# A change to a kernel

A Trainium2 kernel in Tile. Each change is traced through the code before it is run; then its result is given, and at the end why.

## The inputs

From the reference program:

~~~python
D_MODEL = 1024
BATCH = 1
SEQ = 1024
DEPTH = 1
N_META = 16
BLOCK = 128
HEAD_DIM = 64
ROPE_THETA = 10000.0
EPS = 1e-6
NEG_INF = -1e30
SA_HEADS = 8
SA_KV_HEADS = 1
TOPK_MAX = 256
IDX_HEADS = 4
IDX_DIM = 64
SW_HEADS = 8
SW_KV_HEADS = 2
WINDOW = 128
D_FF = 2816
IN_SIZES = (
    SA_HEADS * HEAD_DIM,
    SA_KV_HEADS * HEAD_DIM,
    SA_KV_HEADS * HEAD_DIM,
    IDX_HEADS * IDX_DIM,
    IDX_DIM,
    IDX_HEADS,
    SW_HEADS * HEAD_DIM,
    SW_KV_HEADS * HEAD_DIM,
    SW_KV_HEADS * HEAD_DIM,
    D_MODEL,
    D_MODEL,
)
IN_WIDTH = int(sum(IN_SIZES))
IN_SPLITS = tuple(int(v) for v in np.cumsum(IN_SIZES)[:-1])
kernel_name = "hybrid_dsa_swa_sink_macaron_meta"
_drawn_inputs = setup_inputs
def setup_inputs(seed: int = 0) -> dict:
    key = jax.random.key(seed)
    ks = jax.random.split(key, 20)
    f32 = jnp.float32
    nrm = lambda k, shape, fan_in: jax.random.normal(k, shape, f32) * (fan_in ** -0.5)
    gain = lambda k, shape: 1.0 + 0.01 * jax.random.normal(k, shape, f32)
    L = DEPTH
    return {
        "x": jax.random.normal(ks[0], (BATCH, SEQ, D_MODEL), f32),
        "meta_tokens": jax.random.normal(ks[1], (N_META, D_MODEL), f32),
        "norm_ffn1": gain(ks[2], (L, D_MODEL)),
        "w_ffn1_gate": nrm(ks[3], (L, D_MODEL, D_FF), D_MODEL),
        "w_ffn1_up": nrm(ks[4], (L, D_MODEL, D_FF), D_MODEL),
        "w_ffn1_down": nrm(ks[5], (L, D_FF, D_MODEL), D_FF),
        "norm_mix": gain(ks[6], (L, D_MODEL)),
        "w_in": nrm(ks[7], (L, D_MODEL, IN_WIDTH), D_MODEL),
        "sinks": 0.5 * jax.random.normal(ks[8], (L, SW_HEADS), f32),
        "w_branch_sparse": nrm(ks[9], (L, SA_HEADS * HEAD_DIM, D_MODEL), SA_HEADS * HEAD_DIM),
        "w_branch_swa": nrm(ks[10], (L, SW_HEADS * HEAD_DIM, D_MODEL), SW_HEADS * HEAD_DIM),
        "w_out": nrm(ks[11], (L, D_MODEL, D_MODEL), D_MODEL),
        "norm_ffn2": gain(ks[12], (L, D_MODEL)),
        "w_ffn2_gate": nrm(ks[13], (L, D_MODEL, D_FF), D_MODEL),
        "w_ffn2_up": nrm(ks[14], (L, D_MODEL, D_FF), D_MODEL),
        "w_ffn2_down": nrm(ks[15], (L, D_FF, D_MODEL), D_FF),
        "norm_final": gain(ks[16], (D_MODEL,)),
    }
def setup_inputs(seed=0):
    import zlib
    import numpy as np
    out = dict(_drawn_inputs(seed))
    spreads = {}
    factors = {'norm_ffn1': 8.0, 'norm_mix': 8.0, 'sinks': 8.0, 'norm_ffn2': 8.0, 'norm_final': 5.712}
    for name, (base, spread) in spreads.items():
        noise = np.random.default_rng([zlib.crc32(name.encode()), seed]).standard_normal(out[name].shape)
        drawn = base * np.exp(spread * noise) if base else spread * noise
        out[name] = __import__('jax').numpy.asarray(drawn.astype(out[name].dtype))
    for name, factor in factors.items():
        out[name] = (out[name] * factor).astype(out[name].dtype)
    return out
~~~

## The kernel

This version passes the check below. Parts that the changes do not touch are left out, as marked.

~~~python
from contextlib import ExitStack
import numpy as np
import concourse.bass as bass
import concourse.tile as tile
from concourse import mybir
from concourse._compat import with_exitstack
F16 = mybir.dt.float16
F32 = mybir.dt.float32
I32 = mybir.dt.int32
U16 = mybir.dt.uint16
AF = mybir.ActivationFunctionType
ALU = mybir.AluOpType
P = 128
D = 1024
KD = D // P
SEQ = 1024
META = 16
T = META + SEQ
DFF = 2816
NF = DFF // P
NB = SEQ // P
HD = 64
TOPK = 256
NEG = -1e30
MARK = -3e38
EPS = 1e-6
WS = 256.0
HS = 0.25
HW = (528, 512)
HS0 = (0, 528, 1040)
SUB_ALL = (((0, 272), (272, 528)), ((0, 512),))
SUB_TOK = (((0, 512),), ((0, 512),))
F_GROUPS = ((0, 4), (4, 8), (8, 12), (12, 16), (16, 22))
def blocks_of(subs):
    out = []
    for c0, c1 in subs:
        if (c1 - c0) % P:
            out.append((c0, c0 + META))
            c0 += META
        while c0 < c1:
            out.append((c0, c0 + P))
            c0 += P
    return out
@with_exitstack
def layer_kernel(ctx: ExitStack, tc: tile.TileContext, xT, gains, wgu1, wd1, win, wvi, wbs, wbw, wout,
                 wgu2, wd2, sinks, rope, m_swa0, m_swa, m_sp0, eye, out):
    nc = tc.nc
    cst = ctx.enter_context(tc.tile_pool(name="cst", bufs=1))
    big = ctx.enter_context(tc.tile_pool(name="big", bufs=1))
    dram = ctx.enter_context(tc.tile_pool(name="dram", bufs=1, space=bass.MemoryType.DRAM))
    ph = {}
    def open_phase(name):
        ph["stack"] = ExitStack()
        ph["sb"] = ph["stack"].enter_context(tc.tile_pool(name="sb" + name, bufs=1))
        ph["ps"] = ph["stack"].enter_context(
            tc.tile_pool(name="ps" + name, bufs=1, space=bass.MemoryType.PSUM))
        ph["mix"] = name == "mix"
    def close_phase():
        ph["stack"].close()
    def hp(shape, dt, name):
        return big.tile(shape, dt, tag="hp", name=name, bufs=37)
    def ntmp(name):
        return big.tile([P, 528], F32, tag="nt", name=name, bufs=2)
    def tmp(shape, dt, name):
        return ph["sb"].tile(shape, dt, tag="t", name=name, bufs=6)
    def atmp(shape, dt, name):
        return ph["sb"].tile(shape, dt, tag="ta", name=name, bufs=2)
    def mcst(shape, dt, name, bufs=1):
        return ph["sb"].tile(shape, dt, tag=name, name=name, bufs=bufs)
    def mmps(name):
        return ph["ps"].tile([P, 512], F32, tag="mm", name=name, bufs=3)
    def qkps(name):
        return ph["ps"].tile([P, 512], F32, tag="qk", name=name, bufs=2)
    def trps(name):
        if not ph["mix"]:
            return ph["ps"].tile([P, ph["S"], 512], F32, tag="w", name=name, bufs=8 // ph["S"])[:, 0, :]
        return ph["ps"].tile([P, 512], F32, tag="tr", name=name, bufs=2)
    def small(w, name):
        pool = cst if name.startswith("n_") else ph["sb"]
        return pool.tile([P, w], F32, tag=name, name=name, bufs=2)
    def ptile(name):
        return ph["sb"].tile([P, T], F32, tag="P", name=name, bufs=3)
    open_phase("ffn1")
    ph["S"] = 2
    h = [[hp([P, HW[x]], F32, "h") for _ in range(KD)] for x in range(2)]
    for x in range(2):
        for k in range(KD):
            nc.sync.dma_start(h[x][k], xT[k][:, HS0[x]:HS0[x + 1]])
    ident = cst.tile([P, P], F32, name="ident")
    nc.sync.dma_start(ident, eye)
    g_all = cst.tile([P, 4, KD], F32, name="g_all")
    nc.sync.dma_start(g_all, gains)
    ones = cst.tile([P, 1], F32, name="ones")
    nc.vector.memset(ones, 1.0)
    def load_raw(src, n):
        st = big.tile([P, 1024], F32, tag="wst", name="wst", bufs=2)
        nc.sync.dma_start(st[:, :n], src)
        return st
    def split_w(sp, st, n):
        nc.scalar.activation(sp[:, 0, :n], st[:, :n], AF.Copy, scale=WS)
        nc.vector.scalar_tensor_tensor(sp[:, 1, :n], st[:, :n], WS, sp[:, 0, :n],
                                       op0=ALU.mult, op1=ALU.subtract)
    def wsp_tile():
        return big.tile([P, 2, 1024], F16, tag="wsp", name="wsp", bufs=4)
    def load_w(src, n):
        st = load_raw(src, n)
        sp = wsp_tile()
        split_w(sp, st, n)
        return sp
    def mm3(ps, w, wcols, xt, xcols, start, stop):
        nc.tensor.matmul(ps, w[:, 0, wcols], xt[:, 0, xcols], start=start, stop=False)
        nc.tensor.matmul(ps, w[:, 0, wcols], xt[:, 1, xcols], start=False, stop=False)
        nc.tensor.matmul(ps, w[:, 1, wcols], xt[:, 0, xcols], start=False, stop=stop)
    def proj(ps, w, u, c0, c1):
        nk = len(u)
        for k in range(nk):
            mm3(ps, w, slice(k * P, (k + 1) * P), u[k], slice(c0, c1), k == 0, k == nk - 1)
    def square_into(k, hk, acc):
        w = hk.shape[1]
        if k == 0:
            nc.scalar.activation(acc[:, :w], hk, AF.Square)
        else:
            sq = ntmp("sq")
            nc.scalar.activation(sq[:, :w], hk, AF.Square)
            nc.vector.tensor_add(acc[:, :w], acc[:, :w], sq[:, :w])
    def new_acc():
        return big.tile([P, 528], F32, tag="acc", name="acc", bufs=2)
    def norm_bcast(acc, subs):
        bl = blocks_of(subs)
        nb = len(bl)
        ps = trps("nsum")
        for j, (b0, _) in enumerate(bl):
            nc.tensor.matmul(ps[:, j:j + 1], acc[:, b0:b0 + P], ones, start=True, stop=True)
        a = small(8, "n_a")
        nc.vector.tensor_scalar(a[:, :nb], ps[:, :nb], 1.0 / D, EPS, op0=ALU.mult, op1=ALU.add)
        r = small(8, "n_r")
        nc.scalar.activation(r[:, :nb], a[:, :nb], AF.Sqrt)
        nc.vector.reciprocal(r[:, :nb], r[:, :nb])
        e = small(8, "n_e")
        nc.vector.tensor_mul(e[:, :nb], r[:, :nb], r[:, :nb])
        nc.vector.tensor_mul(e[:, :nb], e[:, :nb], a[:, :nb])
        nc.vector.tensor_scalar(e[:, :nb], e[:, :nb], -0.5, 1.5, op0=ALU.mult, op1=ALU.add)
        nc.vector.tensor_mul(r[:, :nb], r[:, :nb], e[:, :nb])
        res = []
        for s0, s1 in subs:
            ps = trps("nbc")
            for j, (b0, b1) in enumerate(bl):
                if s0 <= b0 < s1:
                    nc.tensor.matmul(ps[:, b0 - s0:b1 - s0], r[:, j:j + 1].to_broadcast([P, P]),
                                     ident[:, :b1 - b0], start=True, stop=True)
            res.append((s0, s1, ps))
        return res
    def norm_u(acc, hs, gi, subs, keep=False):
        width = hs[0].shape[1]
        u = [hp([P, 2, width], F16, "u") for _ in range(KD)]
        rb = hp([P, width], F32, "rb") if keep else None
        for s0, s1, ps in norm_bcast(acc, subs):
            w = s1 - s0
            for k in range(KD):
                t = ntmp("un")
                nc.vector.scalar_tensor_tensor(t[:, :w], hs[k][:, s0:s1], g_all[:, gi, k:k + 1], ps[:, :w],
                                               op0=ALU.mult, op1=ALU.mult)
                nc.scalar.activation(u[k][:, 0, s0:s1], t[:, :w], AF.Copy)
                nc.vector.tensor_sub(u[k][:, 1, s0:s1], t[:, :w], u[k][:, 0, s0:s1])
            if keep:
                nc.scalar.activation(rb[:, s0:s1], ps[:, :w], AF.Copy)
        return (u, rb) if keep else u
    def fpage(shape, dt, name):
        return ph["sb"].tile(shape, dt, tag="fp", name=name, bufs=22)
    def ftmp(name):
        return ph["sb"].tile([P, 528], F32, tag="ft", name=name, bufs=10)
    def wide(name):
        return ph["ps"].tile([P, ph["S"], 512], F32, tag="w", name=name, bufs=8 // ph["S"])
    def ffn(u, rb, hs, gi, wgu, wd, other_half, half_done):
        S = ph["S"]
        wa = hs[0][0].shape[1] // S
        wb = 512 // S
        va = lambda t: t[:, :S * wa].rearrange("p (s w) -> p s w", s=S)
        vb = lambda t: t[:, :512].rearrange("p (s w) -> p s w", s=S)
        def split_x(dst, src):
            nc.scalar.activation(dst[:, 0, :], src, AF.Copy)
            nc.vector.tensor_sub(dst[:, 1, :], src, dst[:, 0, :])
        def new_hid(x):
            made[0] += 1
            return (fpage if made[0] <= 6 else hp)([P, 2, hs[x][0].shape[1]], F16, "hid")
        made = [0]
        def halves_of(x):
            if x == 0:
                return [(s, s * wa, (s + 1) * wa) for s in range(S)]
            return [(0, 0, 512)]
        def plain(ps, w, tiles, x):
            for s, c0, c1 in halves_of(x):
                proj(ps[:, s, :c1 - c0], w, tiles, c0, c1)
        def pview(ps, x):
            return ps[:, :, :wa] if x == 0 else ps[:, 0:1, :512]
        def tview(t, x):
            return va(t) if x == 0 else t[:, None, :512]
        def plain_pair(f):
            ws = [load_w(wgu[2 * f + i], 1024) for i in range(4)]
            vals = [None] * 4
            for x in range(2):
                if x == 1:
                    other_half()
                for i in range(2):
                    pg = wide("pg")
                    plain(pg, ws[2 * i], u[x], x)
                    s = ftmp("silu")
                    nc.scalar.activation(tview(s, x), pview(pg, x), AF.Silu, scale=1.0 / WS)
                    pu = wide("pu")
                    plain(pu, ws[2 * i + 1], u[x], x)
                    nc.vector.scalar_tensor_tensor(tview(s, x), pview(pu, x), HS / WS, tview(s, x),
                                                   op0=ALU.mult, op1=ALU.mult)
                    vals[2 * i + x] = s
            return vals
        def combine(a1, b1, a2, b2):
            t1 = ftmp("t1")
            nc.gpsimd.tensor_sub(vb(t1), vb(b1), va(a1)[:, :, :wb])
            nc.gpsimd.tensor_sub(vb(b1), vb(b2), vb(b1))
            nc.gpsimd.tensor_sub(va(a1)[:, :, :wb], vb(b2), vb(t1))
            nc.gpsimd.tensor_sub(va(a2), va(a2), va(a1))
            return t1, a1, b1, a2
        WT = (512, S * wa, 512, S * wa)
        def make_t():
            res = [[], [], [], []]
            for i in range(4):
                tiles = [ftmp("tu") for _ in range(4)]
                for t, x, k in zip(tiles, (0, 1, 0, 1), (i, i, i + 4, i + 4)):
                    n = hs[x][k].shape[1]
                    nc.vector.scalar_tensor_tensor(t[:, :n], hs[x][k], g_all[:, gi, k:k + 1], rb[x],
                                                   op0=ALU.mult, op1=ALU.mult)
                for lst, t, n in zip(res, combine(*tiles), WT):
                    dst = fpage([P, 2, n], F16, "tb")
                    split_x(dst, t[:, :n])
                    lst.append(dst)
            return res
        def product(ps, w, off, tiles, stride, n, start, stop):
            nk = len(tiles)
            for k in range(nk):
                wc = slice(off + k * P, off + (k + 1) * P)
                for j, (a, y) in enumerate(((0, 0), (0, 1), (1, 0))):
                    for s in range(S):
                        nc.tensor.matmul(ps[:, s, :n], w[:, a, wc], tiles[k][:, y, s * stride:s * stride + n],
                                         start=start and k == 0 and j == 0, stop=stop and k == nk - 1 and j == 2,
                                         skip_group_check=True)
        def sums(s1, s2, s3, s4, a11, a12, a21, a22):
            nc.vector.tensor_add(s1, a21, a22)
            nc.vector.tensor_sub(s2, s1, a11)
            nc.vector.tensor_sub(s3, a11, a21)
            nc.vector.tensor_sub(s4, a12, s2)
        def wide_weights(src1, src2):
            r1 = load_raw(src1, 1024)
            r2 = load_raw(src2, 1024)
            x1 = wsp_tile()
            split_w(x1, r1, 1024)
            sa = ph["sb"].tile([P, 1024], F32, tag="wS", name="sa", bufs=2)
            sb = ph["sb"].tile([P, 1024], F32, tag="wS", name="sb", bufs=2)
            lo, hi = slice(0, 512), slice(512, 1024)
            sums(sb[:, lo], sa[:, lo], sa[:, hi], sb[:, hi], r1[:, lo], r1[:, hi], r2[:, lo], r2[:, hi])
            x2 = wsp_tile()
            split_w(x2, sa, 1024)
            x3 = ph["sb"].tile([P, 2, 1024], F16, tag="ws", name="x3", bufs=2)
            split_w(x3, sb, 1024)
            x4 = ph["sb"].tile([P, 2, 512], F16, tag="w4", name="x4", bufs=2)
            split_w(x4, r2[:, hi], 512)
            return (x1, 0), (x1, 512), (x2, 0), (x2, 512), (x3, 0), (x3, 512), (x4, 0)
        def joint_weights(src, hn):
            r = load_raw(src, 4 * hn)
            q = [slice(i * hn, (i + 1) * hn) for i in range(4)]
            sa = ph["sb"].tile([P, 1024], F32, tag="wS", name="sa", bufs=2)
            sums(sa[:, q[2]], sa[:, q[0]], sa[:, q[1]], sa[:, q[3]], r[:, q[0]], r[:, q[1]], r[:, q[3]], r[:, q[2]])
            x1 = wsp_tile()
            split_w(x1, r, 3 * hn)
            x2 = wsp_tile()
            split_w(x2, sa, 4 * hn)
            return (x1, 0), (x1, hn), (x2, 0), (x2, hn), (x2, 2 * hn), (x2, 3 * hn), (x1, 2 * hn)
        def fast(weights, blocks):
            a11, a12, s2, s3, s1, s4, a22 = weights
            b11, b21, b22, t1, t2, t3, t4 = blocks
            pa, pb = wide("pa"), wide("pb")
            product(pa, *a11, b11, wa, wa, True, True)
            yield "p1", pa[:, :, :wa]
            product(pb, *s2, t2, wa, wa, True, True)
            yield "p6", pb[:, :, :wa]
            pc = wide("pc")
            product(pc, *s3, t3, wb, wb, True, True)
            yield "p7", pc[:, :, :wb]
            pd = wide("pd")
            product(pd, *s1, t1, wb, wb, True, True)
            yield "p5", pd[:, :, :wb]
            product(pa, *a12, b21, wa, wa, False, True)
            yield "c11", pa[:, :, :wa]
            product(pc, *a22, t4, wa, wa, False, True)
            yield "p74", pc[:, :, :wa]
            product(pd, *s4, b22, wb, wb, False, True)
            yield "p53", pd[:, :, :wb]
        def half_products(f, m, blocks, first, done):
            for what, ps in fast(wide_weights(wgu[2 * f + m], wgu[2 * f + 2 + m]), blocks):
                if what == "p1":
                    base = ftmp("base")
                    nc.scalar.activation(va(base), ps, AF.Copy)
                elif what == "p6":
                    nc.vector.tensor_add(va(base), ps, va(base))
                elif what == "c11":
                    first(ps)
                elif what == "p7":
                    c22 = ftmp("c22")
                    nc.vector.tensor_add(vb(c22), ps, va(base)[:, :, :wb])
                elif what == "p5":
                    nc.vector.tensor_add(vb(c22), ps, vb(c22))
                    done(3, c22, vb(c22))
                elif what == "p74":
                    c21 = ftmp("c21")
                    nc.vector.tensor_add(va(c21), ps, va(base))
                    done(2, c21, va(c21))
                else:
                    c12 = va(base)[:, :, :wb]
                    nc.vector.tensor_add(c12, ps, c12)
                    done(1, base, c12)
        def gate_part(f, blocks):
            gates = [None] * 4
            def first(ps):
                t = ftmp("g11")
                nc.scalar.activation(va(t), ps, AF.Silu, scale=1.0 / WS)
                gates[0] = (t, va(t))
            def done(i, t, v):
                if i == 1:
                    c = ftmp("g12")
                    nc.scalar.activation(vb(c), v, AF.Silu, scale=1.0 / WS)
                    gates[1] = (c, vb(c))
                else:
                    nc.scalar.activation(v, v, AF.Silu, scale=1.0 / WS)
                    gates[i] = (t, v)
            half_products(f, 0, blocks, first, done)
            return gates
        def up_part(f, blocks, gates):
            def done(i, v):
                g = gates[i][1]
                nc.vector.scalar_tensor_tensor(g, v, HS / WS, g, op0=ALU.mult, op1=ALU.mult)
            half_products(f, 1, blocks, lambda ps: done(0, ps), lambda i, t, v: done(i, v))
            return [g[0] for g in gates]
        def add_down(d, x, ps, w, src=None):
            hv = va(hs[0][d])[:, :, :w] if x == 0 else vb(hs[1][d])
            nc.vector.scalar_tensor_tensor(hv, ps, DS, hv, op0=ALU.mult, op1=ALU.add)
        DS = 0.5 / (HS * WS)
        def fast_down(d, c0, blocks):
            hn = len(blocks[0]) * P
            for what, ps in fast(joint_weights(wd[d // 2][:, 2 * c0:2 * c0 + 4 * hn], hn), blocks):
                if what == "p1":
                    base = ftmp("base")
                    nc.scalar.activation(va(base), ps, AF.Copy, scale=DS)
                elif what == "p6":
                    nc.vector.scalar_tensor_tensor(va(base), ps, DS, va(base), op0=ALU.mult, op1=ALU.add)
                else:
                    e, x, w = {"c11": (d, 0, wa), "p7": (d + 1, 1, wb), "p5": (d + 1, 1, wb),
                               "p74": (d + 1, 0, wa), "p53": (d, 1, wb)}[what]
                    add_down(e, x, ps, w)
                    if what == "p74":
                        nc.gpsimd.tensor_add(va(hs[0][e]), va(hs[0][e]), va(base))
                    elif what in ("p5", "p53"):
                        nc.gpsimd.tensor_add(vb(hs[1][e]), vb(hs[1][e]), va(base)[:, :, :wb])
        blocks = gates = None
        for g_, (f0, f1) in enumerate(F_GROUPS):
            last = g_ == len(F_GROUPS) - 1
            made[0] = 0
            hid = []
            down = [[] for _ in range(7)]
            for f in range(f0, f1, 2):
                if f == 0:
                    vals = plain_pair(f)
                    blocks = (u[0][:4], u[0][4:], u[1][4:]) + tuple(make_t())
                else:
                    vals = up_part(f, blocks, gates)
                for i, c in enumerate((vals[0], vals[2], vals[3])):
                    dst = new_hid(i // 2)
                    split_x(dst, c[:, :dst.shape[2]])
                    down[i].append(dst)
                if last:
                    dst = new_hid(1)
                    split_x(dst, vals[1][:, :dst.shape[2]])
                    hid += [[down[0][-1], dst], [down[1][-1], down[2][-1]]]
                else:
                    for i, (t, n) in enumerate(zip(combine(*vals), WT)):
                        dst = new_hid(i % 2 ^ 1)
                        split_x(dst, t[:, :n])
                        down[3 + i].append(dst)
                if f + 2 < NF:
                    gates = gate_part(f + 2, blocks)
            if not last:
                for d in range(0, KD, 2):
                    fast_down(d, f0 * P, down)
                continue
            for x in range(2):
                acc = new_acc()
                for d in range(KD):
                    nd = (f1 - f0) * P
                    w = load_w(wd[d // 2][:, 2 * f0 * P + d % 2 * nd:2 * f0 * P + (d % 2 + 1) * nd], nd)
                    ps = wide("pdn")
                    plain(ps, w, [t[x] for t in hid], x)
                    nc.vector.scalar_tensor_tensor(tview(hs[x][d], x), pview(ps, x), DS,
                                                   tview(hs[x][d], x), op0=ALU.mult, op1=ALU.add)
                    square_into(d, hs[x][d], acc)
                    if d == 0:
                        warm = small(1, "n_warm")
                        nc.scalar.activation(warm, acc[:, 0:1], AF.Sqrt)
                if x == 0:
                    half_done(acc)
        return acc
    u1, rb1 = [], []
    def ffn1_norm(x):
        acc = new_acc()
        for k in range(KD):
            square_into(k, h[x][k], acc)
        u, rb = norm_u(acc, h[x], 0, SUB_ALL[x], keep=True)
        u1.append(u)
        rb1.append(rb)
    ffn1_norm(0)
    u2 = []
    hsp = dram.tile([KD, P, T], F32, name="hspill")
    def mix_norm(x, acc):
        u2.append(norm_u(acc, h[x], 1, SUB_ALL[x]))
        for k in range(KD):
            nc.sync.dma_start(hsp[k][:, HS0[x]:HS0[x + 1]], h[x][k])
    acc = ffn(u1, rb1, h, 0, wgu1, wd1, lambda: ffn1_norm(1), lambda acc: mix_norm(0, acc))
    close_phase()
    open_phase("mix")
    mix_norm(1, acc)
    cos, sin = [], []
    for lst, i in ((cos, 0), (sin, 1)):
        for x in range(2):
            t = hp([P, HW[x]], F32, "cs")
            nc.sync.dma_start(t, rope[i][:, HS0[x]:HS0[x + 1]])
            lst.append(t)
    msk0 = mcst([P, META + P], F32, "msk0")
    nc.sync.dma_start(msk0, m_swa0)
# ... lines 435 to 440 left out
    snk8 = mcst([P, 8], F32, "snk8")
    nc.vector.tensor_scalar(snk8, snk, 8.0, None, op0=ALU.mult)
    def rope_split(w1, w2, x, subs):
        ys = [tmp([P, 2, 528], F16, "ry") for _ in range(2)]
        o = subs[0][0]
        for c0, c1 in subs:
            w = c1 - c0
            p1 = mmps("rp1")
# ... lines 449 to 451 left out
            for y, a, b, op in ((ys[0], p1, p2, ALU.subtract), (ys[1], p2, p1, ALU.add)):
                t1 = tmp([P, 528], F32, "rt1")
                t2 = tmp([P, 528], F32, "rt2")
                nc.vector.tensor_mul(t1[:, :w], a[:, :w], cos[x][:, c0:c1])
# ... lines 456 to 460 left out
    def stack_q(ys, qt):
        for j in range(4):
            for hl in range(2):
                for half in range(2):
                    dst = qt[j // 2][hl * 64 + half * 32:hl * 64 + half * 32 + 32, j % 2, :]
                    stack_eng[half].dma_start(dst, ys[half][j * 32:(j + 1) * 32, hl, :512])
    def stack_k(ys, kts, w):
        for half in range(2):
            for j in range(4):
                for dup in range(2):
                    r = dup * 64 + half * 32
                    stack_eng[half].dma_start(kts[j][r:r + 32, :, :w], ys[half][j * 32:(j + 1) * 32, :, :w])
    stack_eng = (nc.sync, nc.sync)
    def q_half(w1, w2, x):
        qt = [hp([P, 2, 512], F16, "q") for _ in range(2)]
        c0 = META if x == 0 else 0
        stack_q(rope_split(w1, w2, x, ((c0, c0 + 512),)), qt)
        return qt
    kt = [[hp([P, 2, HW[x]], F16, "k") for _ in range(4)] for x in range(2)]
    qi, qs, qa = [], [], []
    VW = 196
# ... lines 482 to 484 left out
    def k_half(x):
        w1, w2 = load_w(win[0], 1024), load_w(win[1], 1024)
        stack_k(rope_split(w1, w2, x, SUB_ALL[x]), kt[x], HW[x])
    def q_groups(x, first, n):
        res = []
        for g in range(n):
            w1 = load_w(win[first + 2 * g], 1024)
            w2 = load_w(win[first + 2 * g + 1], 1024)
            res.append(q_half(w1, w2, x))
        return res
# ... lines 495 to 515 left out
    def by_drop(b):
        return P * (b + 1) + META - TOPK < TOPK
    def v_meta(col_of):
        vm = mcst([P, 2, 512], F16, "vm")
        nc.gpsimd.memset(vm, 0.0)
        for hh in range(8):
            o = col_of(hh)
            nc.sync.dma_start(vm[16 * hh:16 * hh + 16, :, 64 * hh:64 * hh + 64], vt[0:16, :, 0, o:o + 64])
        return vm
    def pieces(w):
        n = -(-w // 512)
        step = -(-w // (n * 16)) * 16
        return [(c, min(w, c + step)) for c in range(0, w, step)]
    def qk(ps, qs, hh, b, head, c0, c1):
        lhs = qs[b // 4][hh // 4][(hh % 4) // 2][:, hh % 2, (b % 4) * P:(b % 4 + 1) * P]
        for x in range(2):
            s0, s1 = max(c0, HS0[x]), min(c1, HS0[x + 1])
            if s0 < s1:
                for hl in range(2):
                    nc.tensor.matmul(ps[:, s0 - c0:s1 - c0], lhs, kt[x][head][:, hl, s0 - HS0[x]:s1 - HS0[x]],
                                     start=hl == 0, stop=hl == 1)
    KA, KI, KS = 0, 1, 2
    sc = {}
    def score(b):
        w = META + P * (b + 1)
        raw = ph["sb"].tile([P, w], F32, tag=f"sc{b}", name=f"sc{b}")
# ... lines 542 to 569 left out
    def search(bs):
        n = len(bs)
        nm = f"s{bs[0]}"
        def st(name, dt=I32, bufs=1):
            return mcst([P, n], dt, nm + name, bufs)
        thr = st("thr", F32)
        for j, b in enumerate(bs):
            nc.vector.memset(thr[:, j:j + 1], float(2 * TOPK - 1 - META - P * (b + 1)))
        def accept(bias):
            s = st("S", F32, 2)
            for j, b in enumerate(bs):
                w = META + P * (b + 1)
                junk = ph["sb"].tile([P, T], F16, tag="jk", name="jk", bufs=1)
                nc.scalar.activation(junk[:, :w], sc[b][0], AF.Sign, bias=bias[:, j:j + 1],
                                     accum_out=s[:, j:j + 1])
            d = st("d", bufs=2)
            nc.vector.tensor_tensor(out=d, in0=s, in1=thr, op=ALU.is_ge)
            return d
# ... lines 588 to 603 left out
        for j, b in enumerate(bs):
            w = META + P * (b + 1)
            junk = ph["sb"].tile([P, T], F16, tag="jk", name="jk", bufs=1)
# ... lines 607 to 618 left out
    def select(b, kth):
        w = META + P * (b + 1)
        raw = sc[b][0]
        gt = ph["sb"].tile([P, T], F16, tag="jk", name="gt", bufs=1)[:, :w]
        eq = ph["sb"].tile([P, T], F16, tag="eq", name="eq", bufs=1)[:, :w]
        room = small(8, "room")[:, 0:1]
        nc.vector.tensor_scalar(out=gt, in0=raw, scalar1=kth, scalar2=None, op0=ALU.is_gt, op1=ALU.add,
                                accum_out=room)
        nc.vector.tensor_scalar(room, room, -1.0, float(TOPK), op0=ALU.mult, op1=ALU.add)
        nc.vector.tensor_scalar(eq, raw, kth, None, op0=ALU.is_equal)
        nc.vector.tensor_tensor_scan(eq, eq, eq, 0.0, op0=ALU.add, op1=ALU.bypass)
        nc.vector.tensor_scalar(eq, eq, room, None, op0=ALU.is_le)
        nc.vector.scalar_tensor_tensor(eq, raw, kth, eq, op0=ALU.is_equal, op1=ALU.mult)
        nc.vector.tensor_add(eq, eq, gt)
        nc.vector.tensor_scalar(raw, eq, -1.0, -NEG, op0=ALU.add, op1=ALU.mult)
    def transposed(srcs, pt, base):
        for i in range(0, len(srcs), 4):
            part = srcs[i:i + 4]
            n = len(part) * P
            ps = trps("ptr")
            for j, s in enumerate(part):
                nc.tensor.transpose(ps[:, j * P:(j + 1) * P], s, ident)
            o = (base + i) * P
            nc.scalar.activation(pt[:, 0, o:o + n], ps[:, :n], AF.Copy)
            nc.vector.tensor_sub(pt[:, 1, o:o + n], ps[:, :n], pt[:, 0, o:o + n])
    def mm_pv(ps, pt, po, v, start, stop=False):
        for n, (a, c) in enumerate(((0, 0), (1, 0), (0, 1))):
            nc.tensor.matmul(ps, pt[:, a, po:po + P], v[c], start=start and n == 0, stop=stop and n == 2,
                             skip_group_check=True)
# ... lines 648 to 650 left out
        of = o.rearrange("p h d -> p (h d)")
        ps = trps("otr")
# ... lines 653 to 658 left out
    def pttile(name):
        return ph["sb"].tile([P, 2, 1024], F16, tag="PT", name=name, bufs=2)
    def swa_block(b, qs, oT):
# ... lines 662 to 689 left out
        pv = ph["ps"].tile([P, 512], F32, tag="pv", name="pv_s", bufs=1)
        first = True
# ... lines 692 to 711 left out
    def meta_pv(pv, pm, vm):
        pmt = mcst([P, 2, P], F16, "pmt")
        transposed([pm.rearrange("p h m -> p (h m)")], pmt, 0)
        mm_pv(pv, pmt, 0, (vm[:, 0, :], vm[:, 1, :]), False, stop=True)
    def sparse_block(b, qa, oT):
        w = META + P * (b + 1)
        bias = sp0 if b == 0 else sc[b][1]
        mx = small(24, "b_mx")
        sm = small(8, "b_sm")
        ng = small(8, "b_ng")
        pm = mcst([P, 8, META], F32, "pm", 2)
        pv = ph["ps"].tile([P, 512], F32, tag="pv", name="pv_b", bufs=1)
        pc = pieces(w)
        for hh in range(8):
            pp = ptile("psp")
            prev = MARK
            for i, (c0, c1) in enumerate(pc):
                ps = qkps("ps_a")
                qk(ps[:, :c1 - c0], qa, hh, b, KA, c0, c1)
                cur = mx[:, 3 * hh + i:3 * hh + i + 1]
                nc.vector.tensor_tensor_reduce(out=pp[:, c0:c1], in0=ps[:, :c1 - c0], in1=bias[:, c0:c1],
                                               scale=1.0, scalar=prev, op0=ALU.add, op1=ALU.max, accum_out=cur)
                prev = cur
            nc.vector.tensor_scalar(ng[:, hh:hh + 1], prev, -0.125, None, op0=ALU.mult)
            nc.scalar.activation(pp[:, :w], pp[:, :w], AF.Exp, bias=ng[:, hh:hh + 1], scale=0.125,
                                 accum_out=sm[:, hh:hh + 1])
            nc.vector.tensor_copy(pm[:, hh, :], pp[:, :META])
            pt = pttile("ptb")
            transposed([pp[:, META + i * P:META + (i + 1) * P] for i in range(b + 1)], pt, 0)
            for i in range(b + 1):
                mm_pv(pv[:, hh * HD:(hh + 1) * HD], pt, i * P, (vt[:, 0, i + 1, 0:64], vt[:, 1, i + 1, 0:64]),
                      hh == 0 and i == 0)
        meta_pv(pv, pm, vm_sp)
        rec = small(8, "b_rec")
        nc.vector.reciprocal(rec, sm)
        finish(pv, rec, oT, b)
    def new_oT():
        return ph["sb"].tile([P, 2, 4, 512], F16, tag="oT", name="oT", bufs=3)
# ... lines 750 to 773 left out
    for x in range(2):
        qa.append(q_groups(x, 8, 2))
    vm_sp = v_meta(lambda hh: 0)
    oT_s = [new_oT()]
    kth = search((5, 6, 7))
# ... lines 779 to 783 left out
    def swa_merge(d):
        gw, bw = load_w(win[12 + d], 1024), load_w(wbw[d], 512)
        for x in range(2):
            mg = hp([P, 512], F32, "mg")
            gt, pb = gated(x, gw, bw, oT_w[x])
            nc.vector.scalar_tensor_tensor(mg, gt[:, :512], 1.0, pb, op0=ALU.add, op1=ALU.mult)
            merged[x].append(mg)
    for d in range(4):
        swa_merge(d)
# ... lines 793 to 796 left out
    by_max(4)
    oT_s.append(new_oT())
    for b in range(4, NB):
        if b > 4:
            select(b, kth[b])
        sparse_block(b, qa, oT_s[1])
    h2, u3, rb3 = [], [], []
    def ffn2_norm(x, acc):
        u, rb = norm_u(acc, h2[x], 2, SUB_TOK[x], keep=True)
        u3.append(u)
        rb3.append(rb)
    for x in range(2):
        mT = []
        for d in range(KD):
            gw, bw = load_w(win[20 + d], 1024), load_w(wbs[d], 512)
            mt = hp([P, 2, 512], F16, "mt")
            gt, pb = gated(x, gw, bw, oT_s[x])
            nc.vector.scalar_tensor_tensor(gt[:, :512], gt[:, :512], 1.0, pb, op0=ALU.add, op1=ALU.mult)
            nc.vector.tensor_add(gt[:, :512], gt[:, :512], merged[x][d])
            nc.scalar.activation(mt[:, 0, :], gt[:, :512], AF.Copy, scale=0.5 / WS)
            nc.vector.scalar_tensor_tensor(mt[:, 1, :], gt[:, :512], 0.5 / WS, mt[:, 0, :],
                                           op0=ALU.mult, op1=ALU.subtract)
            mT.append(mt)
        h2.append([])
        acc = new_acc()
        c0 = META if x == 0 else HS0[1]
        for d in range(KD):
            w = load_w(wout[d], 1024)
            t = tmp([P, 528], F32, "hin")
            nc.sync.dma_start(t[:, :512], hsp[d][:, c0:c0 + 512])
            ps = mmps("p_out")
            proj(ps, w, mT, 0, 512)
            hd = hp([P, 512], F32, "h2")
            nc.vector.scalar_tensor_tensor(hd, ps, 1.0 / WS, t[:, :512], op0=ALU.mult, op1=ALU.add)
            h2[x].append(hd)
            square_into(d, hd, acc)
        if x == 0:
            ffn2_norm(x, acc)
    close_phase()
    open_phase("ffn2")
    ph["S"] = 1
    def finish_half(x, acc):
        (s0, s1, ps), = norm_bcast(acc, SUB_TOK[x])
        for k in range(KD):
            t = ftmp("yo")
            nc.vector.scalar_tensor_tensor(t[:, :512], h2[x][k], g_all[:, 3, k:k + 1], ps,
                                           op0=ALU.mult, op1=ALU.mult)
            nc.sync.dma_start(out[k * P:(k + 1) * P, 512 * x:512 * x + 512], t[:, :512])
    acc = ffn(u3, rb3, h2, 2, wgu2, wd2, lambda: ffn2_norm(1, acc), lambda acc: finish_half(0, acc))
    finish_half(1, acc)
    close_phase()
def _layout(inputs):
    a = {k: np.ascontiguousarray(v) for k, v in inputs.items()}
    def chunks(w):
        kin, n = w.shape
        return np.ascontiguousarray(w.reshape(kin // P, P, n // P, P).transpose(2, 1, 0, 3)).reshape(
            n // P, P, kin)
    xT = np.concatenate([a["meta_tokens"], a["x"][0]], axis=0).T
    r = {"xT": np.ascontiguousarray(xT).reshape(KD, P, T)}
    g = np.stack([a["norm_ffn1"][0], a["norm_mix"][0], a["norm_ffn2"][0], a["norm_final"]])
    r["gains"] = np.ascontiguousarray(g.reshape(4, KD, P).transpose(2, 0, 1))
    def gu(n):
        s = np.stack([chunks(a[f"w_ffn{n}_gate"][0]), chunks(a[f"w_ffn{n}_up"][0])], axis=1)
        return np.ascontiguousarray(s.reshape(2 * NF, P, D))
    def down(n):
        c = chunks(a[f"w_ffn{n}_down"][0])
        c = c.reshape(KD // 2, 2, P, NF, P)
        parts = []
        for f0, f1 in F_GROUPS[:-1]:
            ev, od = c[:, :, :, f0:f1:2], c[:, :, :, f0 + 1:f1:2]
            parts += [ev[:, 0], od[:, 0], od[:, 1], ev[:, 1]]
        parts += [c[:, 0, :, F_GROUPS[-1][0]:], c[:, 1, :, F_GROUPS[-1][0]:]]
        return np.ascontiguousarray(np.concatenate(parts, axis=2)).reshape(KD // 2, P, 2 * DFF)
    r["wgu1"], r["wd1"] = gu(1), down(1)
    w = a["w_in"][0]
    sizes = (512, 64, 64, 256, 64, 4, 512, 128, 128, 1024, 1024)
    off = np.concatenate([[0], np.cumsum(sizes)])
    qa, ka, va, qi, ki, wi, qs, ks, vs, ga, gb = [w[:, off[i]:off[i + 1]] for i in range(11)]
    def halves(heads):
        return [np.concatenate([x[:, 32 * i:32 * i + 32] for x in heads], axis=1) for i in range(2)]
    def heads(x, lo, hi):
        return [x[:, HD * i:HD * (i + 1)] for i in range(lo, hi)]
    cols = halves([ka, ki] + heads(ks, 0, 2)) + halves(heads(qi, 0, 4))
    cols += halves(heads(qs, 0, 4)) + halves(heads(qs, 4, 8))
    cols += halves(heads(qa, 0, 4)) + halves(heads(qa, 4, 8)) + [gb, ga]
    r["win"] = chunks(np.concatenate(cols, axis=1))
    vw = np.concatenate([va, vs, wi], axis=1)
    r["wvi"] = np.ascontiguousarray(vw.reshape(KD, P, 196).transpose(1, 0, 2)).reshape(P, KD * 196)
    r["wbs"], r["wbw"] = chunks(a["w_branch_sparse"][0]), chunks(a["w_branch_swa"][0])
    r["wout"] = chunks(a["w_out"][0])
    r["wgu2"], r["wd2"] = gu(2), down(2)
    r["sinks"] = a["sinks"]
    f32 = np.float32
    e = np.arange(0, HD, 2, dtype=f32) / f32(HD)
    inv = f32(1.0) / np.power(np.float64(10000.0), e.astype(np.float64)).astype(f32)
    ang = (np.arange(T, dtype=f32)[None, :] * inv[:, None]).astype(f32).astype(np.float64)
    r["rope"] = np.stack([np.tile(np.cos(ang), (4, 1)), np.tile(np.sin(ang), (4, 1))]).astype(f32) * f32(1.0 / WS)
    i = np.arange(P)[:, None]
    j = np.arange(P)[None, :]
    m = np.arange(META)[None, :]
    neg = lambda ok: np.where(ok, 0.0, NEG).astype(f32)
    cur = neg(j <= i)
    r["m_swa0"] = np.concatenate([neg(P - META + m > i), cur], axis=1)
    r["m_swa"] = np.concatenate([neg(j > i), cur], axis=1)
    r["m_sp0"] = np.concatenate([neg(m >= 0) + np.zeros((P, META), f32), cur], axis=1)
    r["eye"] = np.eye(P, dtype=f32)
    return r
_ORDER = ["xT", "gains", "wgu1", "wd1", "win", "wvi", "wbs", "wbw", "wout", "wgu2", "wd2", "sinks", "rope",
          "m_swa0", "m_swa", "m_sp0", "eye"]
def kernel(**inputs):
# ... lines 907 to 911 left out
    for name in _ORDER:
        arr = np.ascontiguousarray(r[name])
        arrays[f"in_{name}_dram"] = arr
        args.append(nc.dram_tensor(f"in_{name}_dram", arr.shape, mybir.dt.from_np(arr.dtype),
                                   kind="ExternalInput").ap())
    args.append(nc.dram_tensor("out_0_dram", (D, SEQ), F32, kind="ExternalOutput").ap())
    with tile.TileContext(nc) as tc:
        layer_kernel(tc, *args)
    res = _run(nc, [arrays], core_ids=[0])
# ... lines 921 to 923 left out
~~~

## The check

Each version is built for the chip and then run in the instruction-level simulator with its race detector on. The run must end, and the outputs must be finite and agree with the reference within bounds. A version can fail by a data race, a semaphore race, a deadlock, NaN or inf, wrong values, a read of memory that it has not written, or a refusal by the build. The simulator fills memory that was never written with NaN and refuses most reads of bytes that still belong to an earlier tile. Tile gives a tile its slot at its first write; tiles of one tag take their slots in the order in which the code first writes them, while other ready work may be reordered; a deadlock over slots is found when the kernel is built.

## Change 1, to the kernel above

~~~diff
--- before.py
+++ after.py
@@ -30,6 +30,7 @@
 HS0 = (0, 528, 1040)
 SUB_ALL = (((0, 272), (272, 528)), ((0, 512),))
 SUB_TOK = (((0, 512),), ((0, 512),))
+T_STEPS = (2, 0)
 F_GROUPS = ((0, 4), (4, 8), (8, 12), (12, 16), (16, 22))
 def blocks_of(subs):
     out = []
@@ -58,7 +59,7 @@
     def close_phase():
         ph["stack"].close()
     def hp(shape, dt, name):
-        return big.tile(shape, dt, tag="hp", name=name, bufs=37)
+        return big.tile(shape, dt, tag="hp", name=name, bufs=36)
     def ntmp(name):
         return big.tile([P, 528], F32, tag="nt", name=name, bufs=2)
     def tmp(shape, dt, name):
@@ -83,9 +84,10 @@
     open_phase("ffn1")
     ph["S"] = 2
     h = [[hp([P, HW[x]], F32, "h") for _ in range(KD)] for x in range(2)]
-    for x in range(2):
+    def load_h(x):
         for k in range(KD):
             nc.sync.dma_start(h[x][k], xT[k][:, HS0[x]:HS0[x + 1]])
+    load_h(0)
     ident = cst.tile([P, P], F32, name="ident")
     nc.sync.dma_start(ident, eye)
     g_all = cst.tile([P, 4, KD], F32, name="g_all")
@@ -150,14 +152,25 @@
                                      ident[:, :b1 - b0], start=True, stop=True)
             res.append((s0, s1, ps))
         return res
-    def norm_u(acc, hs, gi, subs, keep=False):
+    def fpage(shape, dt, name):
+        return ph["sb"].tile(shape, dt, tag="fp", name=name, bufs=22)
+    def ftmp(name):
+        return ph["sb"].tile([P, 528], F32, tag="ft", name=name, bufs=6)
+    def fbtmp(name):
+        return ph["sb"].tile([P, 528], F32, tag="fb", name=name, bufs=5)
+    def wide(name):
+        return ph["ps"].tile([P, ph["S"], 512], F32, tag="w", name=name, bufs=8 // ph["S"])
+    def norm_u(acc, hs, gi, subs, keep=False, saved=None):
         width = hs[0].shape[1]
         u = [hp([P, 2, width], F16, "u") for _ in range(KD)]
         rb = hp([P, width], F32, "rb") if keep else None
         for s0, s1, ps in norm_bcast(acc, subs):
             w = s1 - s0
-            for k in range(KD):
-                t = ntmp("un")
+            for k in (range(KD) if saved is None else (0, 4, 1, 5, 2, 6, 3, 7)):
+                if saved is not None and k % 4 < 2:
+                    t = saved[k] = ftmp("un")
+                else:
+                    t = ntmp("un")
                 nc.vector.scalar_tensor_tensor(t[:, :w], hs[k][:, s0:s1], g_all[:, gi, k:k + 1], ps[:, :w],
                                                op0=ALU.mult, op1=ALU.mult)
                 nc.scalar.activation(u[k][:, 0, s0:s1], t[:, :w], AF.Copy)
@@ -165,13 +178,7 @@
             if keep:
                 nc.scalar.activation(rb[:, s0:s1], ps[:, :w], AF.Copy)
         return (u, rb) if keep else u
-    def fpage(shape, dt, name):
-        return ph["sb"].tile(shape, dt, tag="fp", name=name, bufs=22)
-    def ftmp(name):
-        return ph["sb"].tile([P, 528], F32, tag="ft", name=name, bufs=10)
-    def wide(name):
-        return ph["ps"].tile([P, ph["S"], 512], F32, tag="w", name=name, bufs=8 // ph["S"])
-    def ffn(u, rb, hs, gi, wgu, wd, other_half, half_done):
+    def ffn(u, rb, hs, gi, wgu, wd, other_half, half_done, saved):
         S = ph["S"]
         wa = hs[0][0].shape[1] // S
         wb = 512 // S
@@ -195,25 +202,32 @@
             return ps[:, :, :wa] if x == 0 else ps[:, 0:1, :512]
         def tview(t, x):
             return va(t) if x == 0 else t[:, None, :512]
+        t_blocks, ahead = [], []
         def plain_pair(f):
             ws = [load_w(wgu[2 * f + i], 1024) for i in range(4)]
             vals = [None] * 4
+            other_half(False)
             for x in range(2):
                 if x == 1:
-                    other_half()
+                    other_half(True)
+                    ahead.append(wide_weights(wgu[2 * f + 4], wgu[2 * f + 6]))
+                    steps = make_t()
+                    for _ in range(2):
+                        t_blocks[:] = next(steps)
                 for i in range(2):
                     pg = wide("pg")
                     plain(pg, ws[2 * i], u[x], x)
-                    s = ftmp("silu")
+                    s = fbtmp("silu")
                     nc.scalar.activation(tview(s, x), pview(pg, x), AF.Silu, scale=1.0 / WS)
                     pu = wide("pu")
                     plain(pu, ws[2 * i + 1], u[x], x)
                     nc.vector.scalar_tensor_tensor(tview(s, x), pview(pu, x), HS / WS, tview(s, x),
                                                    op0=ALU.mult, op1=ALU.mult)
                     vals[2 * i + x] = s
+                    for _ in range(T_STEPS[i] if x else 0):
+                        t_blocks[:] = next(steps)
             return vals
-        def combine(a1, b1, a2, b2):
-            t1 = ftmp("t1")
+        def combine(a1, b1, a2, b2, t1):
             nc.gpsimd.tensor_sub(vb(t1), vb(b1), va(a1)[:, :, :wb])
             nc.gpsimd.tensor_sub(vb(b1), vb(b2), vb(b1))
             nc.gpsimd.tensor_sub(va(a1)[:, :, :wb], vb(b2), vb(t1))
@@ -222,17 +236,25 @@
         WT = (512, S * wa, 512, S * wa)
         def make_t():
             res = [[], [], [], []]
+            def gained(t, x, k):
+                n = hs[x][k].shape[1]
+                nc.vector.scalar_tensor_tensor(t[:, :n], hs[x][k], g_all[:, gi, k:k + 1], rb[x],
+                                               op0=ALU.mult, op1=ALU.mult)
+                return t
+            firsts = []
             for i in range(4):
-                tiles = [ftmp("tu") for _ in range(4)]
-                for t, x, k in zip(tiles, (0, 1, 0, 1), (i, i, i + 4, i + 4)):
-                    n = hs[x][k].shape[1]
-                    nc.vector.scalar_tensor_tensor(t[:, :n], hs[x][k], g_all[:, gi, k:k + 1], rb[x],
-                                                   op0=ALU.mult, op1=ALU.mult)
-                for lst, t, n in zip(res, combine(*tiles), WT):
+                mk = fpage if i < 3 else hp
+                firsts.append([None] * 2 if i > 1 else [gained(mk([P, 528], F32, "tu"), 0, k) for k in (i, i + 4)])
+            for i in range(4):
+                (a1, a2), (b1, b2) = firsts[i], (saved.get(k) or gained(ftmp("tu"), 1, k) for k in (i, i + 4))
+                if a1 is None:
+                    a1, a2 = [gained(hp([P, 528], F32, "tu"), 0, k) for k in (i, i + 4)]
+                tiles = a1, b1, a2, b2
+                for lst, t, n in zip(res, combine(*tiles, ftmp("t1")), WT):
                     dst = fpage([P, 2, n], F16, "tb")
                     split_x(dst, t[:, :n])
                     lst.append(dst)
-            return res
+                yield res
         def product(ps, w, off, tiles, stride, n, start, stop):
             nk = len(tiles)
             for k in range(nk):
@@ -273,12 +295,15 @@
             x2 = wsp_tile()
             split_w(x2, sa, 4 * hn)
             return (x1, 0), (x1, hn), (x2, 0), (x2, hn), (x2, 2 * hn), (x2, 3 * hn), (x1, 2 * hn)
-        def fast(weights, blocks):
+        def fast(weights, blocks, early=False):
             a11, a12, s2, s3, s1, s4, a22 = weights
             b11, b21, b22, t1, t2, t3, t4 = blocks
             pa, pb = wide("pa"), wide("pb")
             product(pa, *a11, b11, wa, wa, True, True)
             yield "p1", pa[:, :, :wa]
+            if early:
+                product(pa, *a12, b21, wa, wa, False, True)
+                yield "c11", pa[:, :, :wa]
             product(pb, *s2, t2, wa, wa, True, True)
             yield "p6", pb[:, :, :wa]
             pc = wide("pc")
@@ -287,36 +312,38 @@
             pd = wide("pd")
             product(pd, *s1, t1, wb, wb, True, True)
             yield "p5", pd[:, :, :wb]
-            product(pa, *a12, b21, wa, wa, False, True)
-            yield "c11", pa[:, :, :wa]
+            if not early:
+                product(pa, *a12, b21, wa, wa, False, True)
+                yield "c11", pa[:, :, :wa]
             product(pc, *a22, t4, wa, wa, False, True)
             yield "p74", pc[:, :, :wa]
             product(pd, *s4, b22, wb, wb, False, True)
             yield "p53", pd[:, :, :wb]
-        def half_products(f, m, blocks, first, done):
-            for what, ps in fast(wide_weights(wgu[2 * f + m], wgu[2 * f + 2 + m]), blocks):
+        def half_products(f, m, blocks, first, done, weights=None):
+            make = fbtmp if m else ftmp
+            for what, ps in fast(weights or wide_weights(wgu[2 * f + m], wgu[2 * f + 2 + m]), blocks, f == 2):
                 if what == "p1":
-                    base = ftmp("base")
+                    base = fbtmp("base")
                     nc.scalar.activation(va(base), ps, AF.Copy)
                 elif what == "p6":
                     nc.vector.tensor_add(va(base), ps, va(base))
                 elif what == "c11":
                     first(ps)
                 elif what == "p7":
-                    c22 = ftmp("c22")
+                    c22 = make("c22")
                     nc.vector.tensor_add(vb(c22), ps, va(base)[:, :, :wb])
                 elif what == "p5":
                     nc.vector.tensor_add(vb(c22), ps, vb(c22))
                     done(3, c22, vb(c22))
                 elif what == "p74":
-                    c21 = ftmp("c21")
+                    c21 = make("c21")
                     nc.vector.tensor_add(va(c21), ps, va(base))
                     done(2, c21, va(c21))
                 else:
                     c12 = va(base)[:, :, :wb]
                     nc.vector.tensor_add(c12, ps, c12)
                     done(1, base, c12)
-        def gate_part(f, blocks):
+        def gate_part(f, blocks, weights=None):
             gates = [None] * 4
             def first(ps):
                 t = ftmp("g11")
@@ -330,7 +357,7 @@
                 else:
                     nc.scalar.activation(v, v, AF.Silu, scale=1.0 / WS)
                     gates[i] = (t, v)
-            half_products(f, 0, blocks, first, done)
+            half_products(f, 0, blocks, first, done, weights)
             return gates
         def up_part(f, blocks, gates):
             def done(i, v):
@@ -346,7 +373,7 @@
             hn = len(blocks[0]) * P
             for what, ps in fast(joint_weights(wd[d // 2][:, 2 * c0:2 * c0 + 4 * hn], hn), blocks):
                 if what == "p1":
-                    base = ftmp("base")
+                    base = fbtmp("base")
                     nc.scalar.activation(va(base), ps, AF.Copy, scale=DS)
                 elif what == "p6":
                     nc.vector.scalar_tensor_tensor(va(base), ps, DS, va(base), op0=ALU.mult, op1=ALU.add)
@@ -367,9 +394,11 @@
             for f in range(f0, f1, 2):
                 if f == 0:
                     vals = plain_pair(f)
-                    blocks = (u[0][:4], u[0][4:], u[1][4:]) + tuple(make_t())
+                    blocks = (u[0][:4], u[0][4:], u[1][4:]) + tuple(t_blocks)
                 else:
                     vals = up_part(f, blocks, gates)
+                if f == 0:
+                    gates = gate_part(2, blocks, ahead.pop())
                 for i, c in enumerate((vals[0], vals[2], vals[3])):
                     dst = new_hid(i // 2)
                     split_x(dst, c[:, :dst.shape[2]])
@@ -379,11 +408,11 @@
                     split_x(dst, vals[1][:, :dst.shape[2]])
                     hid += [[down[0][-1], dst], [down[1][-1], down[2][-1]]]
                 else:
-                    for i, (t, n) in enumerate(zip(combine(*vals), WT)):
+                    for i, (t, n) in enumerate(zip(combine(*vals, (ftmp if f == 0 else fbtmp)("t1")), WT)):
                         dst = new_hid(i % 2 ^ 1)
                         split_x(dst, t[:, :n])
                         down[3 + i].append(dst)
-                if f + 2 < NF:
+                if 0 < f < NF - 2:
                     gates = gate_part(f + 2, blocks)
             if not last:
                 for d in range(0, KD, 2):
@@ -410,9 +439,10 @@
         acc = new_acc()
         for k in range(KD):
             square_into(k, h[x][k], acc)
-        u, rb = norm_u(acc, h[x], 0, SUB_ALL[x], keep=True)
+        u, rb = norm_u(acc, h[x], 0, SUB_ALL[x], keep=True, saved=saved1 if x else None)
         u1.append(u)
         rb1.append(rb)
+    saved1 = {}
     ffn1_norm(0)
     u2 = []
     hsp = dram.tile([KD, P, T], F32, name="hspill")
@@ -420,7 +450,12 @@
         u2.append(norm_u(acc, h[x], 1, SUB_ALL[x]))
         for k in range(KD):
             nc.sync.dma_start(hsp[k][:, HS0[x]:HS0[x + 1]], h[x][k])
-    acc = ffn(u1, rb1, h, 0, wgu1, wd1, lambda: ffn1_norm(1), lambda acc: mix_norm(0, acc))
+    def ffn1_other(ready):
+        if ready:
+            ffn1_norm(1)
+        else:
+            load_h(1)
+    acc = ffn(u1, rb1, h, 0, wgu1, wd1, ffn1_other, lambda acc: mix_norm(0, acc), saved1)
     close_phase()
     open_phase("mix")
     mix_norm(1, acc)
@@ -800,9 +835,9 @@
         if b > 4:
             select(b, kth[b])
         sparse_block(b, qa, oT_s[1])
-    h2, u3, rb3 = [], [], []
+    h2, u3, rb3, saved2 = [], [], [], {}
     def ffn2_norm(x, acc):
-        u, rb = norm_u(acc, h2[x], 2, SUB_TOK[x], keep=True)
+        u, rb = norm_u(acc, h2[x], 2, SUB_TOK[x], keep=True, saved=saved2 if x else None)
         u3.append(u)
         rb3.append(rb)
     for x in range(2):
@@ -842,7 +877,7 @@
             nc.vector.scalar_tensor_tensor(t[:, :512], h2[x][k], g_all[:, 3, k:k + 1], ps,
                                            op0=ALU.mult, op1=ALU.mult)
             nc.sync.dma_start(out[k * P:(k + 1) * P, 512 * x:512 * x + 512], t[:, :512])
-    acc = ffn(u3, rb3, h2, 2, wgu2, wd2, lambda: ffn2_norm(1, acc), lambda acc: finish_half(0, acc))
+    acc = ffn(u3, rb3, h2, 2, wgu2, wd2, lambda ready: ready and ffn2_norm(1, acc), lambda acc: finish_half(0, acc), saved2)
     finish_half(1, acc)
     close_phase()
 def _layout(inputs):
~~~

### Trace

1. Hunks in diff order.
 - `T_STEPS = (2, 0)` is added; tag `hp` drops from 37 to 36 bufs.
 - `load_h(x)` replaces the load loop; only `load_h(0)` runs at once.
 - `ft` drops from 10 to 6 bufs; tag `fb` (5 bufs) is new; the helpers move above `norm_u`.
 - `norm_u` takes `saved`: it visits k as 0,4,1,5,2,6,3,7 and keeps some `un` tiles in `ft`.
 - `plain_pair` calls `other_half` twice, prepares weights in `ahead`, and steps `make_t`, now a generator. `silu` uses `fb`.
 - `combine` receives `t1`. `make_t` puts some `tu` tiles in `fp` or `hp`.
 - `fast` can run the c11 product early. `half_products` takes `weights` and chooses `ft` or `fb`.
 - The group loop runs `gate_part(2)` before the hid splits of f=0.
 - The call sites gain `ffn1_other`, `saved1` and `saved2`.

2. Space. In ffn1 a page is 2112 bytes. `ft`+`fb` is 11 pages against 10, and `hp` loses one: net zero. In ffn2 the `fp` slot grows from 2048 to 2112, because `mk([P, 528], F32, "tu")` is larger; that is 22 × 64 = 1408 bytes, but ffn1 already has 22 slots of 2112 with the same other tags, so ffn2 does not exceed ffn1. The mix phase shrinks. Space closes.

3. Late h[1]. The tiles come from `hp()` early but are first written in `load_h(1)`, reached through `other_half(False)`. Does anything read h[1] earlier? `ffn1_norm(0)` reads h[0]; shapes alone are taken from h[1]. `ffn1_norm(1)` runs in `other_half(True)`, after the loads. In ffn2 `ready and ffn2_norm(1, acc)` does nothing on False, h2 being already written; `acc` there is still the mix accumulator, since `ffn` has not returned. Closed.

4. `hp` slots in ffn1. First writes: h[0] 8, u[0] 8, rb 1, h[1] 8, u[1] 8, rb 1 = 34. `make_t` at i=2 writes two `tu`: 36. At i=3 two more can wait for the i=2 pair, which is freed by `split_x` into `fp`. Does that split need a later `hp` tile? It needs `fp` only, so the wait ends. Afterwards u[1][:4] (4) and both rb are dead: 28 live. Group 0 makes 14 hids, 6 in `fp` and 8 in `hp`: 28 + 8 = 36. An exact fit, with releases that do not depend on the new tiles. In ffn2 the same 34 arises from h2 16, u 16, rb 2.

5. `fp`, 22 slots. `firsts` at i=0 and 1 takes 4; i=2 and 3 are `[None] * 2`. Four `tb` per step give 16; the 4 firsts free after steps 0 and 1. Even with all 4 held the sum is 20. Then 16 live plus 6 hids is 22. Closed exactly.

6. `ft`, 6 slots, during `plain_pair`. `k % 4 < 2` selects 0,4,1,5: four saved tiles. Step 0 takes b1, b2 = saved[0], saved[4] and a `t1` (5th). Step 1 takes saved[1], saved[5] and a `t1` (6th). Step 2 writes two `tu` and one `t1`, in the three slots of step 0, which are released by combine and split into `fp`. Step 3 uses those of step 1. No step needs a later tile of the tag. Closed.

7. Are saved contents right? `saved` is passed only for x=1, where the subs are one range of 512, so no second sub overwrites `saved[k]`. The tile holds h·gain·broadcast over 512 columns, which `gained(..., 1, k)` would compute from `rb`, a copy of the same PSUM row. `combine` changes b1 in place after the two reads that make u; those reads are in the tile history, and Tile orders write after read. Closed.

8. Generator count. Two `next` in x=1 before its i loop, then `T_STEPS[0]` = 2 after i=0, then 0: four in all, and four yields. `t_blocks` holds four lists of length 4. Unpacking the generator expression for (b1, b2) gives two values. The order t1, a1, b1, a2 and `WT` are unchanged. `gpsimd.tensor_sub` operands all lie in SBUF. Closed.

9. Weights ahead. `wide_weights(wgu[4], wgu[6])` matches what `half_products(2, 0)` would load. `wsp` has 4 slots, all held by `ws`. Does x1 of `wide_weights` block its own release? x1 waits for ws[0], last read by `plain(pg, ws[0], u[1], 1)`, later in the code. Those matmuls need u[1], a PSUM `w` slot and nothing from x1; they are other ready work and may pass. x2 waits for ws[1] in the same way through `pu`. `wst` holds r1 and r2 meanwhile, and the next `wst` tile is for `up_part(2)`, not needed by the plain matmuls. `wS`, `ws` and `w4` have two slots each and are empty. No cycle.

10. `fb`, 5 slots, and `ft` in the group loop. The f=0 vals hold 4 `fb`; `gate_part(2)` adds `base`, the 5th. Its g11, c22, c21, g12 hold 4 `ft`. f=0's combine takes `t1` from `ft`: 5 of 6. `up_part(2)` then needs base, c22, c21 in `fb`, after the f=0 vals are split into hids that fit by steps 4 and 5. f=2's combine takes `t1` from `fb`. `gate_part(4)` begins with 4 `ft` held by the f=2 vals: two fit and the others wait for f=2's splits, which precede it and need no new `ft`. For f=4 the hids wait for `fast_down` of group 0, which needs `fb`, `w` and weights, all obtainable. A middle trip, f=10, repeats this. At f=18 `gate_part(20)` is last, and f=20 skips it, as `0 < f < NF - 2` says.

11. Early c11. `product(pa, a12, ...)` follows the p1 consumer, which copies pa to `base` before the generator resumes; Tile orders the next PE write after that read. start is False, so it adds to p1; the Trainium skill states that ScalarE reads and VectorE writes do not touch has_written, and pb, pc, pd sit in other banks. C11 uses only p1 and a12·b21. With S=2, four double banks hold pa to pd: 8 banks. Closed.

12. Mix with 36 `hp` slots. After qa, u2 takes 16, mt and mg at d=0 17: 33. Later, x=1: u2 8, mg 8, h2 8, u and rb 9, mt 1 = 34; then h2 16, mt 8, u/rb 9 = 33. The qa stage is partly unseen: u2 16, cs 4, kt 8, qa 8 = 36 once qi and qs are dead, so it still fits even with every kt kept. The ordering around score, search and swa_block is left out and carries no printed fault.

13. Weighing. Every tag closes, several with no slot to spare. The riskiest access is x1/x2 of the early `wide_weights`, which are written in the code before ws[0] and ws[1], whose slots they wait for, have their last read; `plain(pg, ws[2 * i], u[x], x)` and `plain(pu, ws[2 * i + 1], u[x], x)`, independent of them, close it. Next is `hp` at 36, closed by the 28 + 8 count. The forecast is that the version builds without a slot cycle and gives the reference's values.

Verdict before the run: it passes the check (chance of passing: 82 in 100).

### Result

The version passed the check.

## Why change 1 passed

A near version deadlocked:

~~~text
DeadlockException: Deadlock detected!
Tile t1_751 (needed by I-752, InstTensorTensor from kernel.py::222) is waiting for a slot of tag 'fb' of pool 'sbffn1' (bufs=4); all of that tag's slots are held by silu_298, silu_399, silu_661, silu_714.
Tile pa_999 (needed by I-1001, InstMatmult from kernel.py::247) is waiting for a slot of tag 'w' of pool 'psffn1' (bufs=4); all of that tag's slots are held by pa_790, pb_791, pc_843, pd_870.
Tile x4_1229 (needed by I-1230, InstActivation from kernel.py::101) is waiting for a slot of tag 'w4' of pool 'sbffn1' (bufs=2); all of that tag's slots are held by x4_787, x4_996.
[cut]
~~~

From that version to this one (the hunks that bear on the fault; 15 others are left out):

~~~diff
--- before.py
+++ after.py
@@ -152,5 +153,13 @@
             res.append((s0, s1, ps))
         return res
-    def norm_u(acc, hs, gi, subs, keep=False):
+    def fpage(shape, dt, name):
+        return ph["sb"].tile(shape, dt, tag="fp", name=name, bufs=22)
+    def ftmp(name):
+        return ph["sb"].tile([P, 528], F32, tag="ft", name=name, bufs=6)
+    def fbtmp(name):
+        return ph["sb"].tile([P, 528], F32, tag="fb", name=name, bufs=5)
+    def wide(name):
+        return ph["ps"].tile([P, ph["S"], 512], F32, tag="w", name=name, bufs=8 // ph["S"])
+    def norm_u(acc, hs, gi, subs, keep=False, saved=None):
         width = hs[0].shape[1]
         u = [hp([P, 2, width], F16, "u") for _ in range(KD)]
@@ -167,13 +179,5 @@
                 nc.scalar.activation(rb[:, s0:s1], ps[:, :w], AF.Copy)
         return (u, rb) if keep else u
-    def fpage(shape, dt, name):
-        return ph["sb"].tile(shape, dt, tag="fp", name=name, bufs=22)
-    def ftmp(name):
-        return ph["sb"].tile([P, 528], F32, tag="ft", name=name, bufs=7)
-    def fbtmp(name):
-        return ph["sb"].tile([P, 528], F32, tag="fb", name=name, bufs=4)
-    def wide(name):
-        return ph["ps"].tile([P, ph["S"], 512], F32, tag="w", name=name, bufs=8 // ph["S"])
-    def ffn(u, rb, hs, gi, wgu, wd, other_half, half_done):
+    def ffn(u, rb, hs, gi, wgu, wd, other_half, half_done, saved):
         S = ph["S"]
         wa = hs[0][0].shape[1] // S
@@ -377,4 +398,6 @@
                 else:
                     vals = up_part(f, blocks, gates)
+                if f == 0:
+                    gates = gate_part(2, blocks, ahead.pop())
                 for i, c in enumerate((vals[0], vals[2], vals[3])):
                     dst = new_hid(i // 2)
@@ -386,9 +409,9 @@
                     hid += [[down[0][-1], dst], [down[1][-1], down[2][-1]]]
                 else:
-                    for i, (t, n) in enumerate(zip(combine(*vals, fbtmp("t1")), WT)):
+                    for i, (t, n) in enumerate(zip(combine(*vals, (ftmp if f == 0 else fbtmp)("t1")), WT)):
                         dst = new_hid(i % 2 ^ 1)
                         split_x(dst, t[:, :n])
                         down[3 + i].append(dst)
-                if f + 2 < NF:
+                if 0 < f < NF - 2:
                     gates = gate_part(f + 2, blocks)
             if not last:
~~~

The easiest place to break is tag `fb` around the f=0 pair. `plain_pair` leaves four `silu` tiles in it, and their last readers are the splits and `combine(*vals, ...)`.

In the near version that call was `fbtmp("t1")` with bufs=4. The message shows `t1_751` waiting for `fb`, held by `silu_298, silu_399, silu_661, silu_714`. `combine` needs `t1` first, so the holders could never be released. The `pa_999` and `x4_1229` entries are likely downstream: gate `base` tiles queue behind `t1` in `fb`, so pa to pd stay unread.

Here `(ftmp if f == 0 else fbtmp)("t1")` takes that tile from `ft`, where the four gates of `gate_part(2)` leave two of six slots. The fifth `fb` slot matters as well. `gate_part(2, blocks, ahead.pop())` now precedes the combine, and its `base` needs a slot while four silus are held. With four slots, `base` would wait for silus, while `t1` in `ft` would stand behind `c22`, which reads `base` (not run).

The rule comes from the message and the stated slot behaviour: a tile needed to release all of a tag's holders must not wait on that tag.

On a chip. No chip run of this version is shown, and a pass in the simulator leaves that open.

The trace in hindsight. The forecast was right. Step 10 decided it: four silus plus `base` fill five `fb` slots, and four gates plus `t1` use five of six `ft` slots. The recounts of steps 4, 5, 6 and 8 hold: 28 + 8 = 36 `hp`, 16 + 6 = 22 `fp`, four saved tiles plus two `t1` = 6 `ft`, and four `next` calls.

Step 12 gives no sum for the printed merges, where live sparse keys and queries stand beside `u2` and `mg`; its ordering rested on left-out lines. The pass settles that doubt, and the step 9 doubt about the early `wide_weights` reusing the slots of `ws`, for the build and simulator only.

To carry over. When temporaries are divided among slot tags or a stage is moved ahead of a combine, count the tiles live at that combine in each tag, and check that its scratch tile does not wait on a tag whose holders only that combine releases.
